# A change to a kernel

A Trainium2 kernel in Tile. Each change is traced through the code before it is run; then its result is given, and at the end why.

## The inputs

From the reference program:

~~~python
D_MODEL = 1024
BATCH = 1
SEQ = 512
DEPTH = 1
CHUNK = 64
Q_BLOCK = 128
PLE_DIM = 256
D_FF = 4 * D_MODEL
EPS = 1e-6
GLA_HEADS = 4
GLA_DK = D_MODEL // 16
GLA_DV = D_MODEL // 8
GLA_GATE_RANK = 16
GLA_TAU = 16.0
GLA_WIDTH = GLA_HEADS * GLA_DV
MLA_HEADS = 8
MLA_NOPE = 64
MLA_ROPE = 32
MLA_V = 64
MLA_QK = MLA_NOPE + MLA_ROPE
MLA_Q_RANK = 256
MLA_KV_RANK = 128
MLA_WIDTH = MLA_HEADS * MLA_V
ROPE_THETA = 10000.0
D_MIX = GLA_WIDTH + MLA_WIDTH
IN_SPLITS = (GLA_HEADS * GLA_DK, GLA_HEADS * GLA_DK, GLA_WIDTH, GLA_GATE_RANK,
             GLA_WIDTH, MLA_Q_RANK, MLA_KV_RANK, MLA_ROPE)
D_IN = (GLA_HEADS * GLA_DK * 2 + GLA_WIDTH * 2 + GLA_GATE_RANK
        + MLA_Q_RANK + MLA_KV_RANK + MLA_ROPE)
DEPTH_2 = 2
N_MIXERS = 2
POOL_WINDOWS = (2, 4, 8, 16)
POOL_GROUPS = len(POOL_WINDOWS)
POOL_GW = D_MODEL // POOL_GROUPS
N_HEADS = 16
HEAD_DIM = D_MODEL // N_HEADS
LEFT_CHUNKS = 8
BAND_CHUNKS = LEFT_CHUNKS + 1
BAND = BAND_CHUNKS * CHUNK
REL_CLIP = 256
def setup_inputs(seed=0):
    out = dict(first_inputs(seed))
    for name, value in second_inputs(seed + 1).items():
        if name != "x":
            out[name + "_2"] = value
    return out
def setup_inputs(seed=0):
    import zlib
    import numpy as np
    out = dict(_drawn_inputs(seed))
    spreads = {}
    factors = {'gla_gate_b': 2.862,
     'mla_q_norm': 5.756,
     'mla_kv_norm': 3.155,
     'qk_norm_q': 5.426,
     'qk_norm_k': 5.377,
     'ple_norm': 4.417,
     'b_ple_gate': 4.48,
     'mix_norm_2': 5.76,
     'ffn_norm_2': 4.712,
     'pool_b_2': 4.63,
     'attn_q_norm_2': 8.0,
     'attn_k_norm_2': 8.0,
     'attn_rel_bias_2': 8.0,
     'ffn_conv_b_2': 6.759}
    for name, (base, spread) in spreads.items():
        noise = np.random.default_rng([zlib.crc32(name.encode()), seed]).standard_normal(out[name].shape)
        drawn = base * np.exp(spread * noise) if base else spread * noise
        out[name] = __import__('jax').numpy.asarray(drawn.astype(out[name].dtype))
    for name, factor in factors.items():
        out[name] = (out[name] * factor).astype(out[name].dtype)
    return out
~~~

## The kernel

This version passes the check below. Parts that the changes do not touch are left out, as marked.

~~~python
from contextlib import ExitStack
import numpy as np
import concourse.bass as bass
import concourse.tile as tile
from concourse import mybir
from concourse._compat import with_exitstack
F32 = mybir.dt.float32
F32R = mybir.dt.float32r
I32 = mybir.dt.int32
AF = mybir.ActivationFunctionType
OP = mybir.AluOpType
AX = mybir.AxisListType
P = 128
T = 512
NT = T // P
# ... lines 16 to 21 left out
LEVELS = (64, 32, 16, 8, 4, 2, 1)
# ... lines 23 to 25 left out
RC1 = 6.28125
RC2 = 0.00193500518798828125
RC3 = TWO_PI - RC1 - RC2
MAGIC = 12582912.0
def groups(n, most):
    k = -(-n // most)
    size = [n // k + (i < n % k) for i in range(k)]
    at, out = 0, []
    for s in size:
        out.append(list(range(at, at + s)))
        at += s
    return out
QG1 = [1] * (FF1 // P // 4)
QG2 = [1] + [2] * (FF2 // P // 4 - 1) + [1] * 2
PHASES = (("b11", 0, True, "a11"), ("b21", 1, True, "a12"), ("n3", 2, True, "sum"), ("n2", 0, False, "sum"),
          ("n1", 0, False, "low"), ("b22", 0, False, "sum"), ("t4", 3, True, "a22"))
ORDER = (2, 0, 1, 3, 6, 4, 5)
LOADS = (("sum", 0, -3, (2,)), ("a11", 0, 1, ()), ("a12", 1, 2, ()), ("low", 2, 2.5, (3,)), ("a22", 3, 4, ()))
ADDED = {2: 3, 3: 1}
GIVEN = {0: "a11", 1: "a12", 4: "low", 5: "sum", 6: "a22"}
COLS = {}
ncol = 0
for _name, _n in (
    ("attn_norm", 8), ("mlp_norm", 8), ("ple_norm", 8), ("b_ple", 8), ("mix0", 8), ("mix1", 8), ("ffn0", 8),
    ("ffn1", 8), ("pool_b", 8), ("pool_s", 8), ("q_norm", 2), ("kv_norm", 1), ("mla_gq", 1), ("mla_gk", 1),
    ("att_gq", 1), ("att_gk", 1), ("cw0", 66), ("cw1", 66), ("cb0", 22), ("cb1", 22),
):
    COLS[_name] = ncol
    ncol += _n
class Pace:
    def __init__(self):
        self.free = dict.fromkeys(("tensor", "vector", "scalar", "gpsimd", "sync"), 0.0)
        self.ready, self.open, self.banks, self.table = {}, {}, [0.0] * 8, None
        self.mine, self.again, self.step = set(), set(), 0
    def allot(self, tile):
        self.ready[tile.tensor.name] = self.banks.pop(0)
        self.open[tile.tensor.name] = (0, 0.0)
    def give_up(self, n):
        for name in sorted(self.open, key=lambda k: self.open[k][0])[-n:]:
            self.banks.append(self.open.pop(name)[1])
    @staticmethod
    def size(x):
        return int(np.prod(x.shape[1:]))
    def note(self, engine, op, args, kw):
        aps = [x for x in list(args) + list(kw.values()) if hasattr(x, "tensor") and hasattr(x, "free_size")]
        outs = aps[:1] + ([kw["accum_out"]] if kw.get("accum_out") is not None else [])
        ins = aps[1:] + (aps[:1] if op == "copy_predicated" else [])
        n, m = self.size(outs[0]), max([self.size(x) for x in ins], default=0)
        if engine == "tensor":
            if op == "transpose":
                cost = 0.109
            elif ins[0].dtype == F32R:
                cost = max(0.054, n / 2400)
            else:
                cost = max(0.214, n / 600) * (0.5 if outs[0].shape[0] == 64 else 1)
        elif engine == "vector":
            fast = op in ("tensor_copy", "tensor_scalar") and all(x.space == "SB" or "SB" in str(x.space) for x in aps)
            cost = 0.068 + (m if op == "tensor_reduce" else n) / (1920 if fast else 960)
            if any(n > 1 and x.free_size() == 1 for x in ins):
                cost += 0.063
        elif engine == "scalar":
            cost = 0.09 + n / 1190 + (0.093 if len(outs) > 1 or hasattr(kw.get("scale"), "tensor") else 0)
        elif op == "dma_start":
            cost = 1.0 if engine == "gpsimd" else outs[0].shape[0] * n * 4 / 360e3
        elif engine == "gpsimd":
            cost = 0.23 + 0.165 * n if kw.get("op") == OP.pow else 0.1 + n / (350 if ins else 1400)
        if engine == "scalar":
            f = next((str(x) for x in args if isinstance(x, mybir.ActivationFunctionType)), "")
            if any(f.endswith(x) for x in ("Exp", "Ln", "Sin", "Silu", "Sigmoid")) and f != self.table:
                self.table = f
                cost += 1.28
        needs = ins + [x for x in outs if x.tensor.name not in self.mine or engine != "tensor"]
        start = max([self.free[engine]] + [self.ready.get(x.tensor.name, 0.0) for x in needs])
        if engine == "tensor":
            self.mine.add(outs[0].tensor.name)
            if outs[0].tensor.name in self.again:
                start = max(start, self.open.get(outs[0].tensor.name, (0, 0.0))[1])
        self.free[engine] = start + cost
        self.step += 1
        if engine != "tensor":
            for x in ins:
                if x.tensor.name in self.open:
                    self.open[x.tensor.name] = (self.step, start + cost + 0.08)
        for x in outs:
            self.ready[x.tensor.name] = start + cost + (2.0 if engine == "sync" else 7.0 if op == "dma_start" else 0.08)
class Engine:
    def __init__(self, pace, name, real):
        self.pace, self.name, self.real = pace, name, real
    def __getattr__(self, op):
        call = getattr(self.real, op)
        def issue(*args, **kw):
            self.pace.note(self.name, op, args, kw)
            return call(*args, **kw)
        return issue
class Engines:
    def __init__(self, pace, nc):
        for name in pace.free:
            setattr(self, name, Engine(pace, name, getattr(nc, name)))
class Norm:
    def __init__(self, gain):
        self.gain, self.xs, self.acc, self.count = gain, [None] * KD, None, 0
        self.only, self.keep = gain in ("mlp_norm", "ffn0", "ffn1"), gain in ("ffn0", "ffn1")
        self.ms = self.r = self.R = None
        self.low, self.blocks = [None] * 4, {p[0]: [None] * 4 for p in PHASES}
        self.plain = False
    def has(self, k):
        return lambda: self.xs[k] is not None
    def has_r(self):
        return self.r is not None
    def has_row(self):
        return self.R is not None
class Quad:
    def __init__(self, src):
        self.src, self.tile, self.first, self.own, self.plain = src, {}, False, False, False
class Block:
    NS, N3, NSM = 59, 8, 48
    NW, NL = 4, 7
    AHEAD_M, AHEAD_A = (1, 1), (4, 2)
    SLACK = -0.1
# ... lines 145 to 151 stand in the diff
        self.pace = Pace()
        self.tc, self.nc, self.a = tc, Engines(self.pace, tc.nc), a
        self.sp = ctx.enter_context(tc.tile_pool(name="sp", bufs=1))
        self.pp = ctx.enter_context(tc.tile_pool(name="pp", bufs=1, space=bass.MemoryType.PSUM))
        ctx.enter_context(tc.manual_schedule())
        self.tasks, self.issued = [], 0
        self.units, self.loaded, self.ready_units = [], {}, {}
        self.n_load = self.n_split = self.n_use = self.n_free = 0
        self.banks = 0
        self.done, self.lazy, self.help, self.most = set(), self.LAZY[0], self.HELP[0], 3
    def spawn(self, gen, prio):
        self.issued += 1
        self.tasks.append([(prio, self.issued), gen, None])
        self.step(self.tasks[-1])
    def step(self, task):
        try:
            task[2] = next(task[1])
        except StopIteration:
            self.tasks = [u for u in self.tasks if u is not task]
    def drive(self):
        ready = self.pace.ready
        while self.tasks:
            for t in sorted(self.tasks, key=lambda t: t[0]):
                while callable(t[2]) and t[2]() and t in self.tasks:
                    self.step(t)
            able = [(max([ready.get(x.tensor.name, 0.0) for x in t[2]], default=0.0), t) for t in self.tasks
                    if not callable(t[2])]
            if not able:
                if any(callable(t[2]) and t[2]() for t in self.tasks):
                    continue
                assert not self.tasks, "tasks wait for each other"
                return
            now = self.pace.free["tensor"] + self.SLACK
            best = min([(t[0], t) for at, t in able if at <= now], default=None, key=lambda e: e[0])
            self.step(best[1] if best else min(able, key=lambda e: (e[0], e[1][0]))[1])
    def has(self, what):
        return lambda: what in self.done
    def room(self, most=None):
        most = self.ROOM if most is None else most
        return lambda: self.banks <= most
    def slot(self, name, dt=F32, shape=(P, T)):
        return self.sp.tile(list(shape), dt, tag="s2", bufs=self.NS, name=name)
    def slot3(self, name, dt=F32, shape=(P, 768)):
        return self.sp.tile(list(shape), dt, tag="s3", bufs=self.N3, name=name)
    def small(self, name, n, dt=F32):
        return self.sp.tile([P, 16], dt, tag="sm", bufs=self.NSM, name=name)[:, :n]
    def bank(self, name):
        self.banks += 1
        assert self.banks <= 8
        t = self.pp.tile([P, T], F32, tag="ps", bufs=8, name=name)
# ... lines 202 to 206 left out
    def col(self, name, i=0, rows=slice(0, P)):
        c = COLS[name] + i
        return self.cols[rows, c:c + 1]
    def plan_loads(self):
        self.loads, known = [], set()
        for n, u in enumerate(self.units):
            if not isinstance(u[0], str):
                self.loads.append((n, n, u[0], u[1], None, ()))
            elif u[1] not in known:
                known.add(u[1])
                for name, block, at, more in LOADS:
                    at = -5 if u[1].first and name == "sum" else at
                    self.loads.append((n + at, u[1], u[1].src[block], 1024, name, more))
# ... lines 220 to 238 left out
    def split_unit(self):
# ... lines 240 to 251 left out
        for cs in (slice(0, cols // 2), slice(cols // 2, cols)):
            nc.scalar.activation(h[:, cs], t[:, cs], AF.Copy)
            self.sub(l[:, cs], t[:, cs], h[:, cs].bitcast(F32))
# ... lines 255 to 273 left out
    def unit(self, *shape):
# ... lines 275 to 278 left out
        assert cols == shape[0] * shape[1], (cols, shape)
        self.got = tuple(t[:, :cols].rearrange("p (k n) -> p k n", k=shape[0]) for t in self.ready_units.pop(n))
# ... lines 281 to 284 left out
    def first(self, aps, **cost):
        p = self.pace
        n, at = p.size(aps[0]), max(p.ready.get(x.tensor.name, 0.0) for x in aps)
        done = {e: max(p.free[e], at) + c[0] + n * c[1] + c[2] for e, c in cost.items()}
# ... lines 289 to 292 left out
    def mul(self, out, a, b):
        e = self.first((out, a, b), vector=(0.07, 1 / 960, 0), gpsimd=(0.1, 1 / 430, self.help))
        getattr(self.nc, e).tensor_mul(out, a, b)
    def scaled(self, out, src, col):
        if self.first((out, src, col), vector=(0.13, 1 / 1920, 0), scalar=(0.18, 1 / 1190, self.TURN)) == "vector":
            self.nc.vector.tensor_scalar(out, src, col, None, op0=OP.mult)
        else:
            self.nc.scalar.activation(out, src, AF.Copy, scale=col)
    def copy(self, out, ps):
        if self.first((out, ps), vector=(0.07, 1 / 960, self.TURN), scalar=(0.09, 1 / 1190, 0)) == "vector":
            self.nc.vector.tensor_copy(out, ps)
        else:
            self.nc.scalar.activation(out, ps, AF.Copy)
    def mm3(self, out, a, b, start, stop):
        mm = self.nc.tensor.matmul
        mm(out, a[0], b[0], start=start, stop=False, skip_group_check=True)
        mm(out, a[0], b[1], start=False, stop=False, skip_group_check=True)
        mm(out, a[1], b[0], start=False, stop=stop, skip_group_check=True)
    def hilo(self, name, src, scale=None, rows=P, cols=T):
# ... lines 312 to 314 left out
        if scale is None:
            nc.scalar.activation(hh, src, AF.Copy)
            nc.vector.tensor_sub(ll, src, hh.bitcast(F32))
        else:
            nc.scalar.activation(hh, src, AF.Copy, scale=scale)
# ... lines 320 to 325 left out
    def fm(self, ps, unit, acts, at=0, n=None):
        n = n or unit[0].shape[1]
        for k in range(n):
            yield lambda: acts[k] is not None
            yield [*unit, *acts[k]]
            self.mm3(ps, (unit[0][:, at + k], unit[1][:, at + k]), acts[k], k == 0, k == n - 1)
# ... lines 332 to 345 left out
    def prep(self, norm, d, x, row=True):
# ... lines 347 to 349 left out
    def prep_blocks(self, norm, d, x, row=True):
        k, col = d % 4, self.col(norm.gain, d)
        L, R = slice(0, T // 2), slice(T // 2, T)
# ... lines 353 to 357 left out
    def blocks_low(self, norm, k, x, col, h, l):
        L, R = slice(0, T // 2), slice(T // 2, T)
# ... lines 360 to 371 left out
        self.nc.scalar.activation(h, n, AF.Copy, scale=col)
        self.nc.vector.scalar_tensor_tensor(l, n, col, h.bitcast(F32), op0=OP.mult, op1=OP.subtract)
        norm.blocks["n1"][k] = h, l
    def blocks_high(self, norm, k, x, col, h, l):
        nc = self.nc
        L, R = slice(0, T // 2), slice(T // 2, T)
# ... lines 378 to 383 left out
        nc.scalar.activation(n, x, AF.Copy, scale=col)
# ... lines 385 to 395 left out
        nc.scalar.activation(t[:, L], n[:, L], AF.Copy)
        nc.vector.tensor_sub(t[:, R], n[:, L], t[:, L].bitcast(F32))
        norm.blocks["t4"][k] = t[:, L], t[:, R]
    def square(self, norm, x, row=True, late=True):
# ... lines 400 to 409 left out
    def stats(self, norm, row):
# ... lines 411 to 415 left out
        ps = self.bank("pst")
        for j in range(NT):
            nc.tensor.matmul(ps[:, j:j + 1], norm.acc[:, j * P:(j + 1) * P], self.ones[:, :1], start=True, stop=True,
                             skip_group_check=True)
# ... lines 420 to 428 left out
        for j in range(NT):
            if late:
                nc.scalar.activation(dg[:, j * P:(j + 1) * P], self.ident, AF.Copy, scale=norm.r[:, j:j + 1])
# ... lines 432 to 436 left out
        ps = self.bank("psr")
        nc.tensor.matmul(ps, self.ones, dg, start=True, stop=True)
        R = self.slot("R")
        nc.scalar.activation(R, ps, AF.Copy)
        self.free()
        norm.R = R
    def add_to(self, m, ps, after):
        yield lambda: self.x[m] is not None
        yield [ps, self.x[m]]
        if after == self.store and m == KD - 1:
            for cs in (slice(0, T // 2), slice(T // 2, T)):
                self.nc.vector.tensor_add(self.x[m][:, cs], self.x[m][:, cs], ps[:, cs])
                self.nc.sync.dma_start(self.a["out"][m][:, cs], self.x[m][:, cs])
# ... lines 450 to 456 left out
    def units_mix(self):
        a = self.a
        u = [(a["w_ckv"][0], 1024), (a["w_cq"][0], 1024), (a["w_cq"][1], 1024), (a["w_misc"][0], 512)]
        for ft in range(2):
            u += [(a["w_gqk"][i], 1024) for i in (ft, 2 + ft)]
            u += [(a[w][i], 1024) for w in ("w_gv", "w_gr") for i in (2 * ft, 2 * ft + 1)]
        out = [(a["w_out"][i], 1024) for i in range(8)]
        return u + out
    def mix_start(self, norm):
# ... lines 466 to 473 left out
        ps = self.bank("warm")
# ... lines 475 to 515 left out
        def later():
# ... lines 517 to 521 left out
            nc.vector.tensor_mul(self.gkc[:96], self.col("mla_gq", rows=slice(0, 96)),
                                 self.col("mla_gk", rows=slice(0, 96)))
            yield from self.rope_tables(pi, inv)
        return later()
    def rope_tables(self, pi, inv):
# ... lines 527 to 545 left out
        for i, key in enumerate("qk"):
            t = self.slot("rope" + key)
            for m, src in enumerate((c, s)):
                dst = t[:, m * 128:(m + 1) * 128].rearrange("p (j h i) -> p j h i", j=NT, h=2)
                g = self.rows[:, 128 + 32 * i:160 + 32 * i].rearrange("p (h i) -> p h i", h=2)
                sv = src.rearrange("p (j i) -> p j i", j=NT)
                for h in range(2):
                    v.tensor_mul(dst[:, :, h, :], sv, g[:, None, h, :].to_broadcast([P, NT, 16]))
            self.rope[key] = (t[:, :128].rearrange("p (j n) -> p j n", j=NT), t[:, 128:256].rearrange("p (j n) -> p j n", j=NT))
        self.done.add("rope")
    def latent(self, i, ps, norm):
# ... lines 557 to 562 left out
        else:
            t = self.slot("misc")
            s.activation(t[:48], ps[:48], AF.Copy)
# ... lines 566 to 572 left out
    def lat_stats(self, norm):
        nc, v = self.nc, self.nc.vector
        ps = self.bank("pls")
        for g, tiles in enumerate((self.lat[:1], self.lat[1:])):
            for j in range(NT):
                for i, t in enumerate(tiles):
                    nc.tensor.matmul(ps[:, g * NT + j:g * NT + j + 1], t[2][:, j * P:(j + 1) * P], self.ones[:, :1],
                                     start=i == 0, stop=i == len(tiles) - 1, skip_group_check=True)
# ... lines 581 to 598 left out
    def rotate(self, out, src, tab, j, n):
        v = self.nc.vector
        C, S = (t[:, j] if j is not None else t for t in tab)
# ... lines 602 to 604 left out
        if j is not None:
            C = C[:, None, :].to_broadcast([P, n, 32])
            S = S[:, None, :].to_broadcast([P, n, 32])
# ... lines 608 to 611 left out
    def mla(self, norm):
# ... lines 613 to 615 left out
        yield [t[2] for t in self.lat]
# ... lines 617 to 619 left out
        ps = self.bank("pkr")
# ... lines 621 to 626 left out
        v.tensor_mul(ks, ps[:, :128].rearrange("p (j i) -> p j i", j=NT), norm.r[:, :, None].to_broadcast([P, NT, 32]))
# ... lines 628 to 634 left out
        vm, km = [None] * NT, [self.slot3("km", shape=(P, 8, 96)) for j in range(NT)]
        qm = [self.slot3("qm", shape=(P, 8, 96)) for j in range(NT)]
        qscale = [self.small("qs", 8) for j in range(NT)]
        parts = [0]
        def keys(j, pk, pv):
# ... lines 640 to 643 left out
            s.activation(vm[j], pv, AF.Copy, scale=self.f[:, j:j + 1])
# ... lines 645 to 654 left out
            v.tensor_mul(km[j][:, :, :64], pk.rearrange("p (h i) -> p h i", h=8), ck[:, :, None].to_broadcast([P, 8, 64]))
            self.free()
            v.tensor_mul(km[j][:, :, 64:], krot[:, j, None, :].to_broadcast([P, 8, 32]),
                         rk[:, :, None].to_broadcast([P, 8, 32]))
            parts[0] += 1
        def queries(g, j, ps):
            hs = slice(4 * g, 4 * g + 4)
            yield [ps]
            s.activation(qm[j][:, hs], ps[:, :384].rearrange("p (h i) -> p h i", h=4), AF.Copy)
# ... lines 664 to 693 left out
        def heads():
            for pr in range(4):
# ... lines 696 to 698 left out
                for h in (2 * pr, 2 * pr + 1):
                    for src, sc in ((qm, None), (km, self.gkc[:96])):
# ... lines 701 to 706 left out
                        if sc is None:
                            s.activation(t, ps[:96], AF.Copy)
                        else:
                            s.activation(t, ps[:96], AF.Copy, scale=sc)
# ... lines 711 to 718 left out
    def attend(self, pr, vals, scale, bias, name, ahead, scored):
# ... lines 720 to 724 left out
        def tile_of_queries(t):
            n = (t + 1) * P
            yield self.room(5)
            yield [t for e in qk for pair in e for t in pair]
            pss = [self.bank(name + "sc") for h in range(2)]
            qs = slice(t * P, (t + 1) * P)
# ... lines 731 to 737 left out
            nb, sums, rs = (self.small(name + x, 2) for x in ("nb", "su", "rs"))
# ... lines 739 to 766 left out
            v.reciprocal(rs, sums)
            for h in range(2):
                self.scaled(pts[h][:, :n], pts[h][:, :n], rs[:, h:h + 1])
# ... lines 770 to 785 left out
            for u in side:
                for k in range(u + 1):
                    for h in range(2):
                        nc.tensor.matmul(ob[h * 64:(h + 1) * 64, u * P:(u + 1) * P], vals(k, h),
                                         turned[u][h][:, k * P:(k + 1) * P], start=k == 0, stop=k == u,
                                         skip_group_check=True)
                del turned[u]
            count[1] += len(side)
        def finish():
            yield lambda: count[1] == NT
            yield [ob]
            self.att[pr] = self.hilo("om", ob)
            self.free()
        for t in (3, 2, 1, 0):
            yield lambda: count[0] - count[1] < ahead and count[0] - count[2] < scored
# ... lines 801 to 804 left out
    def gla_inputs(self, norm, ft):
        v = self.nc.vector
        def finish(i, ps):
# ... lines 808 to 815 left out
            (self.gk if i else self.gq)[ft] = t
# ... lines 817 to 821 left out
            yield from self.fm(ps, unit, norm.xs)
            self.used(ps)
            self.spawn(finish(i, ps), 0)
    def gla_values(self, norm, ft):
        v, s = self.nc.vector, self.nc.scalar
        for which in range(2):
            yield self.room(self.ROOM - 1)
            pss = [self.bank("pgv") for b in range(2)]
            yield from self.tm(norm.xs, pss)
            yield norm.has_r
            dst = [self.slot("gg" if which else "vg") for b in range(2)]
            for j in range(NT):
                cs = slice((j % 2) * 256, (j % 2 + 1) * 256)
                s.activation(dst[j // 2][:, cs], pss[j // 2][:, cs], AF.Silu if which else AF.Copy, scale=norm.r[:, j:j + 1])
            self.free(2)
            if which:
                for t in dst:
                    t4 = t.rearrange("p (h i) -> p h i", h=4)
                    self.mul(t4, t4, self.rows[:, None, :128].to_broadcast([P, 4, 128]))
                self.gg[ft] = dst
            else:
                self.vg[ft] = dst
    def gla_gate(self):
        nc, v, s = self.nc, self.nc.vector, self.nc.scalar
        yield lambda: self.gl is not None
        zs = []
        for b in range(2):
            yield self.room(6)
            yield [self.gl, self.w2]
            ps = self.bank("pz")
            for c in range(2):
                j = 2 * b + c
                nc.tensor.matmul(ps[:, c * 256:(c + 1) * 256], self.gl[32:49, j * P:(j + 1) * P], self.w2[32:49],
                                 start=True, stop=True, skip_group_check=True)
            yield [ps]
            na, z = self.slot("na"), self.slot("lz")
            s.activation(na, ps, AF.Abs)
            v.tensor_scalar(z, ps, 0.0, None, op0=OP.min)
            self.free()
            zs.append((na, z))
        self.gl = None
        for na, z in zs:
            s.activation(na, na, AF.Exp, scale=-1.0)
        for na, z in zs:
            s.activation(na, na, AF.Ln, bias=self.ones[:, :1])
        la = []
        for na, z in zs:
            yield [na, z]
            v.tensor_sub(z, z, na)
            yield [z]
            h, l = self.slot("lah", F32R), self.slot("lal", F32R)
# ... lines 873 to 886 stand in the diff
        yield [qk]
        pd = self.bank("pd")
        for j in range(NT):
            nc.tensor.matmul(pd[:, 2 * j:2 * j + 2], qk[:, j * P:(j + 1) * P], self.halves, start=True, stop=True,
                             skip_group_check=True)
        diag = self.small("diag", 8)
        v.tensor_copy(diag, pd[:, :8])
        self.free()
        del qk
        dec, sct, out = {}, {}, []
# ... lines 897 to 903 stand in the diff
                    yield self.room(7)
                    yield [h, l, self.gla_m[i]]
                    ps = self.bank("pe")
                    nc.tensor.matmul(ps[:, :n], h, self.gla_m[i][:, :n], start=True, stop=False)
                    nc.tensor.matmul(ps[:, :n], l, self.gla_m[i][:, :n], start=False, stop=True)
                    e = self.slot("dec")
                    s.activation(e[:, :n], ps[:, :n], AF.Exp)
# ... lines 911 to 930 stand in the diff
                self.mul(c[:, P:2 * P], es[2][:, P:2 * P], k)
                v.tensor_copy(c[:, 2 * P:2 * P + 1], es[2][:, P - 1:P])
                dec[j] = kk, c
        def scores():
            for j in range(NT):
                yield lambda: j in dec and len(sct) < self.SCT
                sc = self.slot("sct")
                self.mul(sc[:, :2 * P].rearrange("p (h t) -> p h t", h=2), self.ident[:, None, :].to_broadcast([P, 2, P]),
                         diag[:, 2 * j:2 * j + 2, None].to_broadcast([P, 2, P]))
# ... lines 940 to 950 stand in the diff
                        mk = self.mask[:, l * 64:(l + 1) * 64].rearrange("p (n b) -> p n b", b=hb)
                        v.copy_predicated(
                            sc[:, :2 * P].rearrange("p (c n a b) -> p c n a b", c=2, a=2, b=hb)[:, :, :, 1, :],
                            mk[:, None].to_broadcast([P, 2, 64 // hb, hb]),
                            ps[:, at:at + P].rearrange("p (c n b) -> p c n b", c=2, b=hb))
                    self.free()
                sct[j] = sc
                self.scored += 1
        def finish(b, ou):
            yield lambda: self.gg[ft] is not None
            yield [ou]
            sq = self.slot("osq")
            s.activation(sq, ou, AF.Square)
            yield [sq]
            ss = self.small("oss", 4)
            v.tensor_reduce(ss, sq.rearrange("p (h i) -> p h i", h=4), axis=AX.X, op=OP.add)
            v.tensor_scalar(ss, ss, 1.0 / 128, EPS, op0=OP.mult, op1=OP.add)
            ro = self.power("ro", ss, 4)
            yield [ro]
            on = self.slot("on")
            for hd in range(4):
                hs = slice(hd * P, (hd + 1) * P)
                v.scalar_tensor_tensor(on[:, hs], ou[:, hs], ro[:, hd:hd + 1], self.gg[ft][b][:, hs], op0=OP.mult, op1=OP.mult)
            yield self.room(7)
            yield [on]
            og = self.og[2 * ft:2 * ft + 2]
            ps = self.bank("pot")
            for h in range(2):
                for c in range(2):
                    nc.tensor.transpose(ps[:, h * 256 + c * P:h * 256 + (c + 1) * P], on[:, c * 256 + h * P:c * 256 + (h + 1) * P],
                                        self.ident)
            bs = slice(b * 256, (b + 1) * 256)
            for h in range(2):
                s.activation(og[h][0][:, bs], ps[:, h * 256:(h + 1) * 256], AF.Copy)
            for h in range(2):
                v.tensor_sub(og[h][1][:, bs], ps[:, h * 256:(h + 1) * 256], og[h][0][:, bs].bitcast(F32))
            self.free()
            out.append(b)
            if len(out) == 2:
                self.done.add(f"gla{ft}")
        self.spawn(decays(), self.PG + ft)
        self.spawn(scores(), self.PG + ft)
        yield lambda: self.vg[ft] is not None
        states = [self.slot("state") for i in range(2)]
        for t in states:
            nc.gpsimd.memset(t[:, :2 * P], 0.0)
        for h in range(2):
            self.og.append((self.slot("ogh", F32R), self.slot("ogl", F32R)))
        for j in range(NT):
            state, new = states[j % 2], states[(j + 1) % 2]
            yield lambda: j in sct
            c = dec.pop(j)[1]
            vs = [self.vg[ft][j // 2][:, (j % 2) * 256 + h * P:(j % 2) * 256 + (h + 1) * P] for h in range(2)]
# ... lines 1004 to 1014 left out
            for h in range(2):
                hs = slice(h * P, (h + 1) * P)
                nc.tensor.matmul(ps[:, hs], sct[j][:, hs], vs[h], start=h == 0, stop=False, skip_group_check=True)
            if j:
                nc.tensor.matmul(ps[:, :2 * P], c[:, :P], state[:, :2 * P], start=False, stop=True, skip_group_check=True)
# ... lines 1020 to 1026 left out
            if j + 1 < NT:
# ... lines 1028 to 1030 left out
                for h in range(2):
                    nc.tensor.matmul(ps[h * 64:(h + 1) * 64, :P], kd[:, h * 64:(h + 1) * 64], vs[h], start=True, stop=True,
                                     skip_group_check=True)
                for h in range(2):
                    rs, hs = slice(h * 64, (h + 1) * 64), slice(h * P, (h + 1) * P)
                    if j:
                        v.scalar_tensor_tensor(new[rs, hs], state[rs, hs], c[rs, 2 * P:2 * P + 1], ps[rs, :P], op0=OP.mult,
                                               op1=OP.add)
                    else:
                        v.tensor_copy(new[rs, hs], ps[rs, :P])
                self.free()
    def part_out(self, acts, after=lambda m: None):
        n = len(acts)
        for u in range(n):
            yield from self.unit(8, 128)
            unit = self.got
            for i in range(8 // n):
                yield self.room()
                ps = self.bank("pw")
                yield from self.fm(ps, unit, acts, i * n, n)
                if i == 8 // n - 1:
                    self.used(ps)
                self.spawn(self.add_to(8 // n * u + i, ps, after), 0)
    def load_x(self, name):
        tiles = [self.slot(name) for d in range(KD)]
        for d in range(KD):
            self.nc.sync.dma_start(tiles[d], self.a["xT"][d])
        return tiles
    def mix(self, norm, after):
        self.att = [None] * 4
        self.lat, self.kr_raw, self.gl, self.wu = [None] * 3, None, None, None
        self.gq, self.gk, self.vg, self.gg, self.og, self.la = [None] * 2, [None] * 2, [None] * 2, [None] * 2, [], None
        later = self.mix_start(norm)
        self.spawn(self.splitter(), 0)
        self.spawn(later, 4)
        self.spawn(self.mla_weights(), 5)
        self.spawn(self.mla(norm), self.PM)
        self.spawn(self.gla_gate(), self.PG)
        for ft in range(2):
            self.spawn(self.gla(ft), self.PG + ft)
        for i in range(4):
            n = 128 if i < 3 else 64
            yield from self.unit(8, n)
            unit = self.got
            yield self.room()
            ps = self.bank("pl")
            yield from self.fm(ps if i < 3 else ps[:64], unit, norm.xs)
            self.used(ps)
            self.spawn(self.latent(i, ps, norm), 0)
        for ft in range(2):
            yield from self.gla_inputs(norm, ft)
            yield from self.gla_values(norm, ft)
        norm.xs = unit = None
        self.x = [None] * KD
        def load():
            last = self.freed_by[-1]
            for d in range(KD):
                yield [last]
                self.x[d] = last = self.slot("x")
                self.nc.sync.dma_start(last, self.a["xT"][d])
        self.spawn(load(), 1)
        yield lambda: None not in self.att[:2] and "gla0" in self.done
        yield from self.part_out(self.og[:2] + self.att[:2])
        yield self.has("gla1")
# ... lines 1095 to 1101 stand in the diff
        q, left = -1, sum(sizes)
        for g, n in enumerate(sizes):
            for i in range(n):
                left -= 1
                if q < 0:
                    order.append((q, 0))
                    units += plain
                elif q in more:
                    quads[q].plain = True
                    for at in (2, 3, 0, 1):
                        order.append((q, at))
                        units.append((quads[q].src[at], 1024))
                else:
                    most = 0 if q == 0 else -(-len(wait) // (n - i)) if left else len(wait) - 2
                    quads[q].first, quads[q].own = q == (0 in more), q == 0 or left + most == 0
                    for at, ph in enumerate(ORDER):
                        order.append((q, ph))
                        units.append(("quad", quads[q], ph))
                        for _ in range(((5, 2, 6, 3) if i and q > 1 + (0 in more) else (5, 6, 4, 3))[:min(most, len(wait))].count(at)):
                            order.append(wait[0][:2])
                            units.append(wait.pop(0)[2])
                q += 1
            for w in wait:
                order.append(w[:2])
                units.append(w[2])
            wait = [("down", (g, u), x) for u, x in enumerate(downs[g])]
        for w in wait:
            order.append(w[:2])
            units.append(w[2])
        return units, order, quads
    def first_tiles(self, norm, take, acts):
        yield self.room(3)
        ps = [self.bank("pf") for w in range(4)]
        for u in range(4):
            yield from self.unit(8, P)
            unit = self.got
            for k in range(2 * u, 2 * u + 2):
                yield lambda: norm.xs[k] is not None
                for w in range(4):
                    yield [*unit, *norm.xs[k]]
                    i = 4 * (k % 2) + w
                    self.mm3(ps[w], (unit[0][:, i], unit[1][:, i]), norm.xs[k], k == 0, k == KD - 1)
            self.used(ps[3])
        self.spawn(self.first_out(norm, ps, take, acts), -2)
    def first_out(self, norm, ps, take, acts):
        rows = [[self.slot3("qr")[:, :T] for w in range(2)] for r in range(2)]
        yield norm.has_row
        for w in range(4):
            yield [ps[w], norm.R]
            take(rows[w // 2][w % 2], ps[w], norm.R)
            self.free()
            if w % 2:
                self.spawn(self.finish(acts, rows, w // 2, 0), -1)
    def plain_row(self, norm, ps, take, acts, rows, r, at):
# ... lines 1156 to 1161 left out
        self.spawn(self.finish(acts, rows, r, at), -1)
    def quads(self, norm, order, quads, sizes, last, after, take, finish, late=None):
# ... lines 1164 to 1168 left out
        ps = quad = rows = None
        for what, i in order:
# ... lines 1171 to 1178 left out
            if quads[what].plain:
                at = what + 1 - group.index(group[what + 1])
# ... lines 1181 to 1193 left out
                if i % 2:
                    self.spawn(self.plain_row(norm, ps, take, acts[group[what + 1]], rows, i // 2, at), -2)
# ... lines 1196 to 1204 left out
            if quad is None:
                if late is not None and what == sum(sizes) - 2:
                    self.spawn(late(), 5)
                ps, quad = [None] * 5, {"norm": norm, "take": take, "rows": [None, None], "left": [2, 2],
                                        "acts": acts[group[what + 1]], "at": what + 1 - group.index(group[what + 1])}
# ... lines 1210 to 1230 left out
    def quad_step(self, i, ps, quad, own):
        s, v = self.nc.scalar, self.nc.vector
        yield [ps[4 if i == 5 and own else PHASES[i][1]]]
        if i in (0, 3, 4):
            name = {0: "c1", 3: "u2", 4: "u4"}[i]
            t = self.slot(name)
            s.activation(t, ps[0], AF.Copy)
# ... lines 1238 to 1271 left out
    def quad_row(self, quad, r, half, src):
# ... lines 1273 to 1277 left out
        cs = slice(half * T // 2, (half + 1) * T // 2)
        for w in range(2):
            quad["take"](quad["rows"][r][w][:, cs], src[:, w * (T // 2):(w + 1) * (T // 2)], norm.R[:, cs])
        quad["left"][r] -= 1
        if quad["left"][r] == 0:
            self.spawn(self.finish(quad["acts"], quad["rows"], r, quad["at"]), -1)
# ... lines 1284 to 1294 left out
    def units_mlp(self):
        a = self.a
        at, downs = 0, []
        for n in QG1:
            downs.append([(a["w_down"][at + i], 1024) for i in range(4 * n)])
            at += 4 * n
# ... lines 1301 to 1303 left out
    def mlp(self, norm, after):
# ... lines 1305 to 1307 left out
        def finish(acts, rows, r, i):
            for w in range(2):
# ... lines 1310 to 1314 left out
                s.activation(h, z, AF.Copy)
# ... lines 1316 to 1323 left out
        ps = self.bank(name)
# ... lines 1325 to 1333 left out
        tiles = [self.slot("pin") for d in range(2)]
# ... lines 1335 to 1339 left out
    def project(self):
        proj = [None] * KD
        def keep(m, ps):
            yield [ps]
            proj[m] = self.slot("proj")
            self.nc.scalar.activation(proj[m], ps, AF.Copy)
# ... lines 1346 to 1379 left out
    def pool(self, norm, after):
# ... lines 1381 to 1394 left out
        def keep(g, b, ps):
            yield [ps]
            for c in range(2):
                s.activation(us[2 * b + c][g // 2][:, (g % 2) * 256:(g % 2 + 1) * 256], ps[:, c * 256:(c + 1) * 256], AF.Copy)
            self.free()
            kept[0] += 1
        for u in range(2):
            yield from self.unit(4, 256)
            unit = self.got
            for gg in range(2):
                g = 2 * u + gg
                yield norm.has(2 * g + 1)
                for b in range(2):
# ... lines 1408 to 1410 left out
                    for c in range(2):
                        js = slice((2 * b + c) * P, (2 * b + c + 1) * P)
                        for k in range(2):
                            x = norm.xs[2 * g + k]
                            self.mm3(ps[:, c * 256:(c + 1) * 256], (x[0][:, js], x[1][:, js]),
                                     (unit[0][:, gg * 2 + k], unit[1][:, gg * 2 + k]), k == 0, k == 1)
# ... lines 1417 to 1429 left out
        for m in range(KD):
# ... lines 1431 to 1434 left out
            for j in range(NT):
                n = PW if j < NT - 1 else P
                nc.tensor.matmul(ps[:, j * P:j * P + n], us[j][m // 4][:, (m % 4) * P:(m % 4 + 1) * P],
                                 pmat(m // 2, j == 0)[:, :n], start=j == 0, stop=j == NT - 1, skip_group_check=True)
            self.spawn(finish(m, ps), 0)
    def units_ffn(self, L):
        a = self.a
        at, downs = 0, []
        for n in QG2:
            downs.append([(a[f"w_fo{L}"][at + i], 1024) for i in range(2 * n)])
            at += 2 * n
# ... lines 1446 to 1449 left out
    def ffn(self, L, norm, after):
        v, s = self.nc.vector, self.nc.scalar
        cw = [lambda i, t=t: self.col(f"cw{L}", t * 22 + i) for t in range(3)]
        def finish(acts, rows, r, i):
# ... lines 1454 to 1469 left out
            for w, b in enumerate(gates.pop((i, id(acts)))):
                y = rows[0][w]
                yield [b, y]
                self.mul(y, y, b)
# ... lines 1474 to 1476 left out
        yield from self.quads(norm, *self.order["ffn", L], QG2, 2, after, self.mul, finish)
# ... lines 1478 to 1485 left out
    def attention(self, norm, after):
        nc, v, s = self.nc, self.nc.vector, self.nc.scalar
        self.att, self.qk, self.va, self.heads, self.free_heads = [None] * 8, {}, {}, {}, 2
        gc = self.small("agc", 1)
        v.scalar_tensor_tensor(gc, self.col("att_gq"), 8.0, self.col("att_gk"), op0=OP.mult, op1=OP.mult)
        ex, half = [], (slice(0, 64), slice(64, P))
        def heads():
            for pr in range(8):
# ... lines 1494 to 1497 left out
                kk = None
                for h in range(2):
                    nc.gpsimd.memset(ql[h][half[1 - h]].bitcast(F32), 0.0)
                for w in range(2):
# ... lines 1502 to 1507 left out
                    if w == 0:
                        for h, o in ((0, 0), (1, 1), (0, 1), (1, 0)):
                            s.activation(qh[h][half[o]], ps[half[h]], AF.Copy)
                        for h in range(2):
                            v.tensor_sub(ql[h][half[h]], ps[half[h]], qh[h][half[h]].bitcast(F32))
                    else:
                        kk = [self.slot("akk", F32R) for h in range(2)]
                        for h in range(2):
                            s.activation(kk[h][half[h]], ps[half[h]], AF.Copy, scale=gc[half[h]])
                        for h in range(2):
                            v.scalar_tensor_tensor(kk[h][half[1 - h]], ps[half[h]], gc[half[h]],
                                                   kk[h][half[h]].bitcast(F32), op0=OP.mult, op1=OP.subtract)
                    self.free()
                self.heads[pr] = [[(qh[h], kk[h]), (ql[h], kk[h])] for h in range(2)]
        def norms(g, w, b, ps):
# ... lines 1523 to 1525 left out
            if w == 0:
                s.activation(t, ps, AF.Copy)
# ... lines 1528 to 1533 left out
            v.tensor_add(ssv, ssv, ex[0][:, 2 * b:2 * b + 2, None].to_broadcast([P, 2, 4]))
            c = self.power("ac", ss, 8)
            if w:
                yield [c]
                v.tensor_mul(t.rearrange("p (h i) -> p h i", h=8), ps.rearrange("p (h i) -> p h i", h=8),
                             c[:, :, None].to_broadcast([P, 8, 64]))
                self.free()
            self.qk[g, w, b] = (t, c)
        def keep(g, b, ps):
# ... lines 1543 to 1548 left out
            for c in range(2):
                cs = slice(c * 256, (c + 1) * 256)
                s.activation(t[:, cs], ps[:, cs], AF.Copy, scale=norm.r[:, 2 * b + c:2 * b + c + 1])
# ... lines 1552 to 1580 left out
        yield lambda: None not in self.att[:4]
        yield from self.part_out(self.att[:4])
        yield lambda: None not in self.att[:6]
        yield from self.part_out(self.att[4:6])
        yield lambda: None not in self.att
        yield from self.part_out(self.att[6:], after)
        self.att = self.va = self.qk = None
    QUADS = ("mlp", "ffn0", "ffn1")
    STAGES = ("mix", "mlp", "ple", "pool", "ffn0", "att", "ffn1")
    GAIN = dict(mix="attn_norm", mlp="mlp_norm", ple="ple_norm", pool="mix0", ffn0="ffn0", att="mix1", ffn1="ffn1")
    def everything(self, stages):
        nc, a = self.nc, self.a
        units = dict(mix=self.units_mix, mlp=self.units_mlp, ple=self.units_ple, pool=self.units_pool,
                     ffn0=lambda: self.units_ffn(0), att=self.units_att, ffn1=lambda: self.units_ffn(1))
# ... lines 1595 to 1611 left out
        nc.scalar.activation(warm, self.ones[:, :1], AF.Copy)
        self.spawn(self.main(stages), 9)
        self.drive()
    def main(self, stages):
        run = dict(mix=self.mix, mlp=self.mlp, ple=self.ple, pool=self.pool, att=self.attention,
                   ffn0=lambda *x: self.ffn(0, *x), ffn1=lambda *x: self.ffn(1, *x))
        rows = dict(pool=False, att=False)
# ... lines 1619 to 1646 left out
def pack_fm(w, kts):
    k, m = w.shape
    t = w.reshape(k // P, P, m // P, P)[kts]
    return np.ascontiguousarray(t.transpose(2, 1, 0, 3)).reshape(m // P, P, len(kts) * P)
def pack_tm(w, n=512, ks=2):
    k, m = w.shape
# ... lines 1653 to 1660 left out
def pack_quads(w):
    k, q = w.shape[:2]
# ... lines 1663 to 1667 left out
def pack_downs(w, tiles, sizes):
    at, parts = 0, []
    for n in sizes:
        parts.append(list(range(at, at + n * tiles)))
        at += n * tiles
    return pack_parts(w, parts)
def decay_matrix():
    j, i = np.arange(P)[:, None], np.arange(P)[None, :]
    out = []
    for h in LEVELS:
# ... lines 1678 to 1682 left out
def level_mask():
    s = np.arange(P)[:, None]
    out = []
    for h in LEVELS:
# ... lines 1687 to 1700 left out
def lay_out(x, p, positions, attn_norm, w_in, gla_gate_w2, gla_gate_b, gla_out_norm, mla_q_norm, mla_w_uq, mla_kv_norm,
# ... lines 1702 to 1710 left out
    gq, gk, gv, gl, gr, cq, ckv, kr = np.split(w, np.cumsum([256, 256, 512, 16, 512, 256, 128]), axis=1)
# ... lines 1712 to 1715 left out
    o["w_gqk"] = np.concatenate([pack_fm(gq, all8), pack_fm(gk, all8)])
# ... lines 1717 to 1732 left out
        both = np.stack([w.reshape(DM, -1, 2, P) for w in (ffn_w_val_2[L], ffn_w_gate_2[L])], 2)
# ... lines 1734 to 1751 left out
    ):
        t = columns(np.ascontiguousarray(val))
        cols[:, COLS[name]:COLS[name] + t.shape[1]] = t
# ... lines 1755 to 1760 left out
def kernel(**inputs):
# ... lines 1762 to 1766 left out
    for name, a in laid.items():
        arrays[f"in_{name}"] = a
        aps[name] = nc.dram_tensor(f"in_{name}", a.shape, mybir.dt.from_np(a.dtype), kind="ExternalInput").ap()
    aps["out"] = nc.dram_tensor("out_0_dram", (KD, P, T), F32, kind="ExternalOutput").ap()
# ... lines 1771 to 1775 left out
~~~

## The check

Each version is built for the chip and then run in the instruction-level simulator with its race detector on. The run must end, and the outputs must be finite and agree with the reference within bounds. A version can fail by a data race, a semaphore race, a deadlock, NaN or inf, wrong values, a read of memory that it has not written, or a refusal by the build. The simulator fills memory that was never written with NaN and refuses most reads of bytes that still belong to an earlier tile. Tile gives a tile its slot at its first write; tiles of one tag take their slots in the order in which the code first writes them, while other ready work may be reordered; a deadlock over slots is found when the kernel is built.

## Change 1, to the kernel above

~~~diff
--- before.py
+++ after.py
@@ -145,7 +145,7 @@
     ROOM = 6
     PM, PG = 2, 3
     LAZY = 3, 2
-    DEC, SCT = 1, 1
+    DEC, SCT = 2, 1
     LATE = 2.0
     HELP, TURN = (0.0, 1e3), 1.0
     def __init__(self, ctx, tc, a):
@@ -873,14 +873,19 @@
             s.activation(h, z, AF.Copy, scale=1.0 / 16)
             v.scalar_tensor_tensor(l, z, 1.0 / 16, h.bitcast(F32), op0=OP.mult, op1=OP.subtract)
             la.append((h, l))
-        self.qpad = [self.slot("gqt") for i in range(2)]
-        for t in self.qpad:
-            nc.gpsimd.memset(t, 0.0)
         self.la, self.scored = la, 0
     def gla(self, ft):
         nc, v, s = self.nc, self.nc.vector, self.nc.scalar
         yield lambda: self.la is not None and self.gq[ft] is not None and self.gk[ft] is not None
-        gq, gk, qpad = self.gq[ft], self.gk[ft], self.qpad
+        gq, gk = self.gq[ft], self.gk[ft]
+        qz = []
+        for b in range(2):
+            t = self.slot("gqz")
+            nc.gpsimd.memset(t, 0.0)
+            for c in range(2):
+                rs = slice(c * 64, c * 64 + 64)
+                s.activation(t[rs, c * 256:(c + 1) * 256], gq[rs, b * 256:(b + 1) * 256], AF.Copy)
+            qz.append(t.rearrange("p (c t) -> p c t", c=2))
         qk = self.slot("qk")
         self.mul(qk, gq, gk)
         yield self.room(7)
@@ -897,7 +902,7 @@
         def decays():
             for j in range(NT):
                 js = slice(j * P, (j + 1) * P)
-                yield lambda: self.scored == NT * ft + j and len(dec) < self.DEC
+                yield lambda: self.scored >= NT * ft + j - 1 and len(dec) < self.DEC
                 h, l = (t[:, (j % 2) * 256 + ft * P:(j % 2) * 256 + ft * P + P] for t in self.la[j // 2])
                 es = []
                 for i, n in enumerate((512, 384, 256)):
@@ -911,20 +916,19 @@
                     self.free()
                     es.append(e)
                 q, k, kk = gq[:, js], gk[:, js], []
+                qj = qz[j // 2][:, :, (j % 2) * P:(j % 2 + 1) * P]
                 for i, n in enumerate((4, 3)):
                     yield [es[i]]
                     ev = es[i][:, :n * P].rearrange("p (l t) -> p l t", l=n)
-                    b = self.slot("gkt")
+                    b, qt = self.slot("gkt"), self.slot("gqt")
                     self.mul(b[:, :n * P].rearrange("p (l t) -> p l t", l=n), ev, k[:, None, :].to_broadcast([P, n, P]))
-                    kk.append(b)
                     for l_ in range(n):
                         hb = LEVELS[4 * i + l_]
                         ev = es[i][:, l_ * P:(l_ + 1) * P].rearrange("p (n a b) -> p n a b", a=2, b=hb)[:, :, 1, :]
-                        qv = q.rearrange("p (n a b) -> p n a b", a=2, b=hb)[:, :, 1, :]
-                        for c in range(2):
-                            rs = slice(c * 64, c * 64 + 64)
-                            dst = qpad[i][rs, l_ * P + c * 64:l_ * P + c * 64 + 64].rearrange("p (n b) -> p n b", b=hb)
-                            self.mul(dst, ev[rs], qv[rs])
+                        qv = qj.rearrange("p c (n a b) -> p c n a b", a=2, b=hb)[:, :, :, 1, :]
+                        self.mul(qt[:, l_ * P:(l_ + 1) * P].rearrange("p (c n b) -> p c n b", c=2, b=hb),
+                                 ev[:, None].to_broadcast([P, 2, 64 // hb, hb]), qv)
+                    kk.append((b, qt))
                 yield [es[2]]
                 c = self.slot("gcd")
                 self.mul(c[:, :P], es[2][:, :P], q)
@@ -940,11 +944,11 @@
                 kk = dec[j][0]
                 for i, ls in enumerate((range(4), range(4, 7))):
                     yield self.room(6)
-                    yield [qpad[i], kk[i]]
+                    yield kk[i]
                     ps = self.bank("plv")
                     for l in ls:
                         cs = slice((l - 4 * i) * P, (l - 4 * i + 1) * P)
-                        nc.tensor.matmul(ps[:, cs], kk[i][:, cs], qpad[i][:, cs], start=True, stop=True,
+                        nc.tensor.matmul(ps[:, cs], kk[i][0][:, cs], kk[i][1][:, cs], start=True, stop=True,
                                          skip_group_check=True)
                     for l in ls:
                         hb, at = LEVELS[l], (l - 4 * i) * P
@@ -1095,7 +1099,7 @@
         yield from self.part_out(self.og[2:])
         yield lambda: None not in self.att
         yield from self.part_out(self.att[2:], after)
-        self.att = self.og = self.gg = self.vg = self.gq = self.gk = self.la = self.qpad = None
+        self.att = self.og = self.gg = self.vg = self.gq = self.gk = self.la = None
     @staticmethod
     def units_quads(plain, src, downs, sizes, more=()):
         quads, units, order, wait = [Quad(src[4 * i:4 * i + 4]) for i in range(sum(sizes) - 1)], [], [], []
~~~

### Trace

1. The hunks in order.
- `DEC, SCT = 2, 1`: two entries may sit in `dec` instead of one.
- `gla_gate`: two `gqt` tiles of tag `s2`, zeroed once and shared as `self.qpad`, are gone.
- `gla`: two `gqz` tiles of tag `s2` per `ft`, zeroed on gpsimd and filled by four ScalarE copies; views `[P, 2, 256]`.
- `decays` gate: `==` becomes `>= NT*ft + j - 1`.
- `decays` body: a fresh `gqt` beside each `gkt`; one 4-dim product per level replaces two half-partition products; `kk` now holds pairs.
- `scores`: the yield and both matmul operands follow the pairs. Banks `plv` are unchanged.
- `mix` end: `self.qpad` leaves the reset.

2. Contents of `gqz`. For b=0, c=0: `t[0:64, 0:256] <- gq[0:64, 0:256]`. For c=1: `t[64:128, 256:512] <- gq[64:128, 0:256]`. For b=1 the source columns are 256:512. Each copy has matching 64 x 256 operands, and source and destination start on the same partition (0 or 64). The memset on the whole tile precedes the copies, so `t[64:128, 0:256]` and `t[0:64, 256:512]` stay 0. Could a copy land before the memset on another engine? Tile tracks the write-after-write between the two and adds the wait. All 512 columns are written before any read.

3. Who supplies `gq`? The gate at the head of `gla` requires `self.gq[ft] is not None`, and the visible assignment `(self.gk if i else self.gq)[ft] = t` sets it. The lines filling `t` are left out. The old code read the same bytes through `q`, so the moved read is later than the assignment either way.

4. Index of a chunk. `qj = qz[j // 2][:, :, (j % 2) * P:(j % 2 + 1) * P]`. j=0: tile 0, tokens 0:128. j=1: tile 0, columns 128:256 of each c block, which are tokens 128:256. j=3: tile 1, columns 128:256, which are tokens 384:512. These agree with `js = slice(j*P, (j+1)*P)`.

5. Shape of the product, by level. i=0, l_=0, hb=64: `qv` is `[P,2,1,64]`; `ev` is `[P,1,64]`, broadcast to `[P,2,1,64]`; the destination, 128 columns split as `(c n b)`, is `[P,2,1,64]`. Middle, hb=8: n=8, all `[P,2,8,8]`. Last, i=1, l_=2, hb=1: n=64, all `[P,2,64,1]`. Output column is `l_*P + c*64 + n*hb + b`, the address the removed `dst` had. On rows of the other head the factor is 0, so the padding zeros return, provided `ev` is finite; the removed code used those same `ev` rows for the head that owns them.

6. Is the operand legal? Each has a partition dimension and three later dimensions; in the broadcast `ev` one of them has step 0. The Trainium skill, on DVE scalar operands, describes the two-tensor layout as three 3-D patterns, and on SBUF it says partitions come from dim 0 and later dims are element steps; the free part here is three dims. The kept `copy_predicated` has the same partition-plus-c-n-b form. Both inputs start at partition 0, so the quadrant hazard of two-input VectorE instructions does not arise. All three tiles are SBUF, so `self.mul` may take VectorE or gpsimd.

7. Unwritten bytes. For i=1, n=3, so `qt` is written only in columns 0:384. `scores` runs l=4,5,6 with `cs` 0:128, 128:256, 256:384. `gkt` is written over the same `n*P`. No read reaches column 384. Closed by `range(4, 7)`.

8. Pair handling. `kk.append((b, qt))`; `dec[j] = kk, c`; `kk = dec[j][0]`; `yield kk[i]` yields a tuple. `drive` iterates `for x in t[2]` after `callable(t[2])` is false, so a tuple serves as the list did. `kk[i][0]` is stationary keys and `kk[i][1]` the queries, the old operand order.

9. Does the looser gate let a tile be overwritten? Formerly `qpad` was one buffer, hence `==`. Now `gqt` is new each trip, so decays for j+1 write other tiles than scores for j read. `dec` is local to each `gla`, so the two values of ft do not share keys.

10. Can tasks wait in a ring? ft=0: j=0 needs scored >= -1, j=1 needs >= 0, j=2 needs >= 1, j=3 needs >= 2. `scores` needs `j in dec and len(sct) < 1`; the main loop pops `dec[j]` after `j in sct`. With two in `dec`, scores still advances j and the pop reopens room. For ft=1, j=0 needs scored >= 3, reached after ft=0 scores j=2. No gate refers to something that follows it. PSUM: decays take `pe` under `room(7)` and free it without a yield between, so no bank is kept across a wait.

11. Slots of `s2`, 59 in all. Old peak in this part: 2 `qpad`, 2 `gkt`, 1 `gcd`, 3 `dec`, about 8. New: with one entry finished (2 `gkt`, 2 `gqt`, 1 `gcd`) and a second under construction (5 plus 3 `dec`), 13, plus up to 4 `gqz`, 17. Growth is up to 9 slots of 2048 bytes inside a fixed pool, so SBUF bytes do not grow. Could 59 tiles be held while a new first write is due, which could become a slot deadlock? Other visible holders include `la` 4, gq/gk 4, qk up to 2, vg and gg up to 8, `state` up to 4, og up to 8, and x or `norm.xs`. The attention side adds `vm`, `om` and probability tiles. Many do not overlap: x replaces `norm.xs`, and gla0 temporaries end as gla1 starts. The total at the peak depends on the schedule and on left-out lines, so it cannot be formed.

12. Correction to step 11: 17 is an upper figure. The `es` tiles of a finished trip have their last access in that trip, and all four `gqz` coexist only when ft=1 inputs are ready before ft=0 ends, which the early `gla_inputs` makes likely. The growth is therefore roughly 5 to 9.

13. Leftover names. Visible uses of `qpad` are all removed: creation, unpack, decays, scores, reset. `qz` lives in the generator frame and ends with it.

14. Weighing. Arithmetic, shapes, first writes and gates close on printed lines; Tile orders the cross-engine accesses. The riskiest new access is the first write of `gqt` with `dec` already holding an entry; its data side closes on the fresh tile per trip and on `self.mul(qt[:, l_ * P:(l_ + 1) * P]...)` covering all that the matmul reads. The remaining danger is slot exhaustion, a deadlock at build, possible but not shown. The forecast is a pass by a modest margin.

Verdict before the run: it passes the check (chance of passing: 57 in 100).

### Result

The version passed the check.

## Why change 1 passed

A near version failed with a data race:

~~~text
PsumBankConflict: PSUM bank conflict (core 0): PE WRITE(plv_1104) and the earlier PE WRITE(plv_1104) both use PSUM bank 3, partitions 0-31, and nothing orders them: the earlier instruction is PE instruction #398 and engine PE is only synchronized with PE instructions through #371. PSUM collision: two Tensor Engine matmuls from different row tiles (stationary operands at SBUF partitions 0 and 64, tiling mode 64x128) write the same PSUM bank quadrant (partitions 0-127 and 0-127) without ordering. The PE array runs different row tiles of one tiling mode concurrently; on trn2 this is NRT error 1004 (PSUM_COLLISION) at 4 or more fp32 columns per matmul and silently wrong sums at 1-2 columns.
[cut]
~~~

From that version to this one (the hunks that bear on the fault; one other is left out):

~~~diff
--- before.py
+++ after.py
@@ -879,4 +879,12 @@
         yield lambda: self.la is not None and self.gq[ft] is not None and self.gk[ft] is not None
         gq, gk = self.gq[ft], self.gk[ft]
+        qz = []
+        for b in range(2):
+            t = self.slot("gqz")
+            nc.gpsimd.memset(t, 0.0)
+            for c in range(2):
+                rs = slice(c * 64, c * 64 + 64)
+                s.activation(t[rs, c * 256:(c + 1) * 256], gq[rs, b * 256:(b + 1) * 256], AF.Copy)
+            qz.append(t.rearrange("p (c t) -> p c t", c=2))
         qk = self.slot("qk")
         self.mul(qk, gq, gk)
@@ -909,13 +917,17 @@
                     es.append(e)
                 q, k, kk = gq[:, js], gk[:, js], []
+                qj = qz[j // 2][:, :, (j % 2) * P:(j % 2 + 1) * P]
                 for i, n in enumerate((4, 3)):
                     yield [es[i]]
                     ev = es[i][:, :n * P].rearrange("p (l t) -> p l t", l=n)
-                    pair = []
-                    for name, x in (("gkt", k), ("gqt", q)):
-                        b = self.slot(name)
-                        self.mul(b[:, :n * P].rearrange("p (l t) -> p l t", l=n), ev, x[:, None, :].to_broadcast([P, n, P]))
-                        pair.append(b)
-                    kk.append(pair)
+                    b, qt = self.slot("gkt"), self.slot("gqt")
+                    self.mul(b[:, :n * P].rearrange("p (l t) -> p l t", l=n), ev, k[:, None, :].to_broadcast([P, n, P]))
+                    for l_ in range(n):
+                        hb = LEVELS[4 * i + l_]
+                        ev = es[i][:, l_ * P:(l_ + 1) * P].rearrange("p (n a b) -> p n a b", a=2, b=hb)[:, :, 1, :]
+                        qv = qj.rearrange("p c (n a b) -> p c n a b", a=2, b=hb)[:, :, :, 1, :]
+                        self.mul(qt[:, l_ * P:(l_ + 1) * P].rearrange("p (c n b) -> p c n b", c=2, b=hb),
+                                 ev[:, None].to_broadcast([P, 2, 64 // hb, hb]), qv)
+                    kk.append((b, qt))
                 yield [es[2]]
                 c = self.slot("gcd")
@@ -936,10 +948,7 @@
                     ps = self.bank("plv")
                     for l in ls:
-                        cs, at = slice((l - 4 * i) * P, (l - 4 * i + 1) * P), (l - 4 * i) * P
-                        for c in range(2):
-                            rs = slice(c * 64, c * 64 + 64)
-                            qv = kk[i][1][rs, cs].rearrange("p (n a b) -> p n a b", a=2, b=LEVELS[l])[:, :, 1, :]
-                            nc.tensor.matmul(ps[:, at + c * 64:at + c * 64 + 64], kk[i][0][rs, cs], qv, start=True, stop=True,
-                                             skip_group_check=True)
+                        cs = slice((l - 4 * i) * P, (l - 4 * i + 1) * P)
+                        nc.tensor.matmul(ps[:, cs], kk[i][0][:, cs], kk[i][1][:, cs], start=True, stop=True,
+                                         skip_group_check=True)
                     for l in ls:
                         hb, at = LEVELS[l], (l - 4 * i) * P
~~~

The easiest place to break is where one head's 64 contraction rows must be kept from the other's. The near version did it by slicing: `kk[i][0][rs, cs]` with `rs` 0:64, then 64:128, both into one `plv` bank. Its message reports exactly that: stationary operands at SBUF partitions 0 and 64, tiling mode 64x128, both writing partitions 0-127 of bank 3. The conflicting pair is two such matmuls, one with c=0 and one with c=1. Their columns differ (64 each), which does not help. The deciding rule stands in the message and on the Trainium skill's PSUM page: different row tiles of one tiling mode may not write one bank and quadrant unordered, and software must order them.

This version uses `nc.tensor.matmul(ps[:, cs], kk[i][0][:, cs], kk[i][1][:, cs]`. All 128 rows contract in a single row tile. The head selection moves into data: `nc.gpsimd.memset(t, 0.0)` plus copies of only `t[rs, c * 256:(c + 1) * 256]` leave the other head's rows zero, and the `qt` product, 128 columns per level, carries those zeros along.

The kernel before the change was protected likewise, by zero-padded `qpad` under full-row matmuls. The new padding also removes the shared buffer, so the looser `scored` gate overwrites nothing still being read. Behaviour on a chip: not run.

The trace in hindsight. The forecast was right. Steps 2, 5 and 8 decided it: zeros, product address and full-tile operands. No step asked about row tiles sharing a bank, the near version's fault.

Step 12 is false: "17 is an upper figure". `dec` is local to each `ft`, and ft=1 j=0 needs only scored >= 3. At scored 3, ft=0 may still hold the `gcd` of j=2 and the tiles of j=3 while ft=1 builds j=0, an overlap that the 17 does not count. Step 11's 17 has the same gap, so the growth of "roughly 5 to 9" is not a bound either. Step 11's "gla0 temporaries end as gla1 starts" is false as well: `mix` spawns both `gla` tasks together, and the ft=1 decays may begin while ft=0 still holds its last entries.

Step 11's slot doubt rested on left-out lines; the build settles it for this version. The deadlock it feared is absent here.

To carry over. When a change splits or merges a matmul's contraction rows, check whether matmuls of one tiling mode with different stationary start partitions write the same PSUM bank and quadrant; disjoint columns do not separate them, while zero-padding over the full rows keeps one row tile.
